# A change to a kernel

A Trainium2 kernel in raw Bass. Each change is traced through the code before it is run; then its result is given, and at the end why.

## The inputs

From the reference program:

~~~python
D_MODEL = 1024
BATCH = 1
SEQ = 2048
DEPTH = 1
MEM_LEN = 256
GLA_HEADS = 4
GLA_DK = D_MODEL // 16
GLA_DV = D_MODEL // 8
GLA_KW = GLA_HEADS * GLA_DK
GLA_WIDTH = GLA_HEADS * GLA_DV
GLA_GATE_RANK = 16
GLA_TAU = 16.0
GLA_CHUNK = 64
CONV_CH = D_MODEL // 4
CONV_WIDTH = 3
XA_HEADS = 4
XA_DH = D_MODEL // 16
XA_WIDTH = XA_HEADS * XA_DH
MIX_WIDTH = GLA_WIDTH + CONV_CH + XA_WIDTH
IN_SIZES = (GLA_KW, GLA_KW, GLA_WIDTH, GLA_WIDTH, GLA_GATE_RANK,
            CONV_CH, CONV_CH, CONV_CH, XA_WIDTH)
IN_COLS = sum(IN_SIZES)
D_FF = 4 * D_MODEL
LN_EPS = 1e-5
RMS_EPS = 1e-6
kernel_name = "hybrid_gla_shortconv_memxattn_deepnorm"
_drawn_inputs = setup_inputs
def setup_inputs(seed: int = 0) -> dict:
    key = jax.random.key(seed)
    ks = jax.random.split(key, 20)
    f32 = jnp.float32
    beta = (8.0 * DEPTH) ** -0.25
    def nrm(k, shape, scale):
        return jax.random.normal(k, shape, f32) * scale
    L = DEPTH
    return {
        "x": jax.random.normal(ks[0], (BATCH, SEQ, D_MODEL), f32),
        "mem": jax.random.normal(ks[1], (BATCH, MEM_LEN, D_MODEL), f32),
        "w_in": nrm(ks[2], (L, D_MODEL, IN_COLS), D_MODEL ** -0.5),
        "w_gate_up": nrm(ks[3], (L, GLA_GATE_RANK, GLA_KW), GLA_GATE_RANK ** -0.5),
        "b_gate": nrm(ks[4], (L, GLA_KW), 0.1),
        "conv_w": nrm(ks[5], (L, CONV_WIDTH, CONV_CH), CONV_WIDTH ** -0.5),
        "gla_norm_g": 1.0 + nrm(ks[6], (L, GLA_DV), 0.02),
        "w_mem_kv": nrm(ks[7], (L, D_MODEL, 2 * XA_WIDTH), D_MODEL ** -0.5),
        "w_out": nrm(ks[8], (L, MIX_WIDTH, D_MODEL), beta * MIX_WIDTH ** -0.5),
        "ln1_g": 1.0 + nrm(ks[9], (L, D_MODEL), 0.02),
        "ln1_b": nrm(ks[10], (L, D_MODEL), 0.02),
        "w_ff1": nrm(ks[11], (L, D_MODEL, D_FF), D_MODEL ** -0.5),
        "w_ff2": nrm(ks[12], (L, D_FF, D_MODEL), beta * D_FF ** -0.5),
        "ln2_g": 1.0 + nrm(ks[13], (L, D_MODEL), 0.02),
        "ln2_b": nrm(ks[14], (L, D_MODEL), 0.02),
    }
def setup_inputs(seed=0):
    import zlib
    import numpy as np
    out = dict(_drawn_inputs(seed))
    spreads = {}
    factors = {'b_gate': 6.1,
     'gla_norm_g': 22.899,
     'ln1_g': 2.734,
     'ln1_b': 2.766,
     'ln2_g': 7.522,
     'ln2_b': 7.883,
     'mem': 3.957,
     'w_mem_kv': 3.886}
    for name, (base, spread) in spreads.items():
        noise = np.random.default_rng([zlib.crc32(name.encode()), seed]).standard_normal(out[name].shape)
        drawn = base * np.exp(spread * noise) if base else spread * noise
        out[name] = __import__('jax').numpy.asarray(drawn.astype(out[name].dtype))
    for name, factor in factors.items():
        out[name] = (out[name] * factor).astype(out[name].dtype)
    return out
~~~

## The kernel

This version passes the check below. Parts that the changes do not touch are left out, as marked.

~~~python
from contextlib import ExitStack
import concourse.bass as bass
from concourse import mybir
F32 = mybir.dt.float32
F32R = mybir.dt.float32r
U8 = mybir.dt.uint8
ALU = mybir.AluOpType
ACT = mybir.ActivationFunctionType
AX_X = mybir.AxisListType.X
P = 128
BLK = 512
CH = 128
# ... lines 13 to 19 left out
RAW = 2
RING = 4
J_OUT_A, J_XQ, J_Q, J_OUT_B, J_K, J_C0, J_H0, J_V = 0, 4, 6, 8, 12, 14, 15, 16
# ... lines 23 to 42 left out
def hybrid_layer(nc, x, mem, w_in, w_gate_up, b_gate, conv_w, gla_norm_g, w_mem_kv, w_out,
                 ln1_g, ln1_b, w_ff1, w_ff2, ln2_g, ln2_b, normed, out):
    S, D = x.shape[1], x.shape[2]
    KT = D // P
    NBLK = S // BLK
# ... lines 48 to 51 left out
    assert (KT, NBLK, M, DFF) == (8, 4, 256, 4096)
    x_rows = x[0]
# ... lines 54 to 65 left out
    def slot_source(j):
        for half, j0 in ((0, J_OUT_A), (1, J_OUT_B)):
            if j0 <= j < j0 + 4:
                k = 2 * K_ORDER[j - j0]
                return wout_v[:, k:k + 2, 512 * half:512 * half + 512]
        if J_V <= j < J_V + 4:
            return win_v[:, 2 * (j - J_V):2 * (j - J_V) + 2, COL_V:COL_V + 512]
        return win_v[:, :, SLOT_COL[j]:SLOT_COL[j] + P]
    with ExitStack() as ctx:
        def sb(name, shape, dt=F32):
            return ctx.enter_context(nc.sbuf_tensor(name, shape, dt))
        def sem(name):
            return ctx.enter_context(nc.semaphore(name))
        raw = sb("raw", [P, RAW, 1024])
        w_hi = sb("w_hi", [P, RING, 1024], F32R)
        w_lo = sb("w_lo", [P, RING, 1024], F32R)
        ident = sb("ident", [P, P])
        eps_ln = sb("eps_ln", [P, 1])
# ... lines 84 to 87 left out
        ff = Shared()
        ff.g1_col = sb("g1_col", [P, KT])
        ff.b1_col = sb("b1_col", [P, KT])
        ff.stats = sb("f_stats", [P, NT, 2, 6])
        ff.mvar = sb("f_mvar", [P, NT, 2])
        ff.rstd = sb("f_rstd", [P, NT])
        ff.nmean = sb("f_nmean", [P, NT])
        ones = sb("ones", [P, P])
        few = sb("few", [P, 28])
        with ExitStack() as at_x_piece:
            mk_low = at_x_piece.enter_context(nc.sbuf_tensor("mk_low", [P, 2, M], F32R))
        x_piece = sb("x_piece", [P, 1024])
        with ExitStack() as expand:
            def expand_sb(name, shape, dt=F32):
                return expand.enter_context(nc.sbuf_tensor(name, shape, dt))
# ... lines 103 to 112 left out
            with ExitStack() as late:
                ff.x_hi = late.enter_context(nc.sbuf_tensor("x_hi", [P, 4, 7, 512], F32R))
                ff.x_lo = late.enter_context(nc.sbuf_tensor("x_lo", [P, 4, 7, 512], F32R))
            with ExitStack() as early:
                early.enter_context(nc.sbuf_tensor("x_hi_first", [P, 3, 7, 512], F32R))
                x_ops2 = early.enter_context(nc.sbuf_tensor("x_ops2", [P, 2048], F32))
                early.enter_context(nc.sbuf_tensor("x_hi_rest", [P, 1536], F32))
                early.enter_context(nc.sbuf_tensor("x_lo_first", [P, 3, 7, 512], F32R))
                early.enter_context(nc.sbuf_tensor("x_lo_part", [P, 1560], F32))
                x_piece2 = early.enter_context(nc.sbuf_tensor("x_piece2", [P, 1024], F32))
# ... lines 123 to 125 left out
        with ExitStack() as contract:
            def contract_sb(name, shape, dt=F32):
                return contract.enter_context(nc.sbuf_tensor(name, shape, dt))
            contract_sb("expand_part", [P, 12288 + 3072])
            with ExitStack() as at_acc0:
                ff.held_hi = at_acc0.enter_context(nc.sbuf_tensor("held_hi", [P, 4, 1024], F32R))
                ff.held_lo = at_acc0.enter_context(nc.sbuf_tensor("held_lo", [P, 4, 1024], F32R))
# ... lines 133 to 137 left out
        rows = sb("rows", [P, 4, D])
# ... lines 139 to 158 left out
        with ExitStack() as at_gin:
            xq_low = at_gin.enter_context(nc.sbuf_tensor("xq_low", [P, 2, BLK], F32R))
        gin = sb("gin", [P, 2, BLK])
        with ExitStack() as at_y_raw:
            lowT = at_y_raw.enter_context(nc.sbuf_tensor("lowT", [6 * RANK, BLK], F32R))[:, :]
# ... lines 164 to 184 left out
        main_banks = ctx.enter_context(nc.psum_tensor("main", [P, RING, 512], F32))
        main = [main_banks[:, i, :] for i in range(RING)]
        sc_banks = ctx.enter_context(nc.psum_tensor("sc", [P, 2, 512], F32))
        sc = [sc_banks[:, i, :] for i in range(2)]
# ... lines 189 to 194 stand in the diff
        sc_done = [sem(f"sc_done{i}") for i in range(2)]
# ... lines 196 to 198 left out
        x_landed = [sem(f"x_landed{i}") for i in range(4)]
        res_landed = [sem(f"res_landed{i}") for i in range(4)]
# ... lines 201 to 207 stand in the diff
        low_hi_done, low_split, gate_hi = sem("low_hi_done"), sem("low_split"), sem("gate_hi")
# ... lines 209 to 216 left out
        ff.banks, ff.main_banks, ff.sc_banks = [sc[0], sc[1], ob, aux], main_banks, sc_banks
        ff.main, ff.xg_banks = main, [[sc[0], sc[1]], [ob, aux]]
        ff.col_landed = sem("col_landed")
        ff.x_blocks_landed, ff.x_turned = sem("x_blocks_landed"), sem("x_turned")
        ff.x_piece_landed = [sem(f"x_piece_landed{i}") for i in range(2)]
        ff.xg_done, ff.x_evac, ff.x_sum = sem("xg_done"), sem("x_evac"), sem("x_sum")
        ff.x_hi_done, ff.x_lo_done = sem("x_hi_done"), sem("x_lo_done")
        ff.w1_landed = [sem(f"w1_landed{i}") for i in range(4)]
        ff.w_sum, ff.slot_used = sem("w_sum"), sem("slot_used")
        ff.sem, ff.raw, ff.w_hi, ff.w_lo, ff.ident, ff.eps_ln = sem, raw, w_hi, w_lo, ident, eps_ln
# ... lines 227 to 238 stand in the diff
            eng.wait_ge(aux_done, AUX_USES * NBLK)
        def slot_n(t, j):
            if isinstance(t, int) and t == 0 and j < 8:
                return j
            return 28 * t - 4 + j
        def turn(t, j):
# ... lines 245 to 254 stand in the diff
            return (t, j + 4) if j + 4 < 28 else (t + 1, j + 4 - 28)
        def level_view(tile, s):
            return tile.rearrange("p (n w) -> p n w", w=2 * s)
        class Steps:
            def __init__(self, eng, semaphore, base):
                self.eng, self.semaphore, self.base, self.count = eng, semaphore, base, 0
# ... lines 261 to 263 left out
            def settle(self):
                self.eng.wait_ge(self.semaphore, self.base + self.count)
        @block.sync
        def _(sp):
            def load(t, j, source):
# ... lines 269 to 275 stand in the diff
            for m in range(2):
                sp.dma_start(mem_rows[m], mem[0, P * m:P * m + P, :]).then_inc(mem_landed[m], 16)
            def load_kv(i):
                src = wkv_v[:, :, P * i:P * i + P] if i < 2 else wkv_v[:, 4 * (i - 2):4 * (i - 2) + 4, 256:512]
                sp.dma_start(kv_raw[i].rearrange("p (k n) -> p k n", k=src.shape[1]), src).then_inc(
                    raw_landed[i] if i < 2 else kv_landed[i - 2], 16)
            def load_first(j):
                sp.dma_start(rows[:, j, :], x_rows[P * j:P * j + P, :]).then_inc(first_landed[j], 16)
            load_kv(0)
            load_kv(1)
            load_first(0)
            load_kv(2)
# ... lines 288 to 290 left out
            load_first(3)
# ... lines 292 to 308 stand in the diff
            sp.dma_start(w1_block(ff.w_raw[2]), w1_source(w1_v, 0, 2)).then_inc(ff.w1_landed[2], 16)
        @block.gpsimd
        def _(pool):
# ... lines 312 to 319 left out
            for dst, src in ((low_raw, win_v[:, :, COL_LOW:COL_LOW + RANK]),
# ... lines 321 to 323 left out
                with nc.allow_non_contiguous_dma(reason="a few short rows, once"):
                    pool.dma_start(dst, src).then_inc(small_landed, 16)
            for c in range(2):
                with nc.allow_non_contiguous_dma(reason="a few short rows, once"):
# ... lines 328 to 346 left out
            def load_rows(t, j, landed):
                pool.nop(nofuse=True)
                pool.dma_start(rows[:, j, :], x_rows[bass.ds(BLK * t + P * j, P), :]).then_inc(landed[j], 16)
# ... lines 350 to 352 left out
            def store_normed(t, j):
# ... lines 354 to 367 stand in the diff
                    pool.wait_ge(stored[j], 16 * t)
# ... lines 369 to 373 left out
            for t in range(1, NBLK - 1):
                mixer_block(t, t + 1, x_landed)
# ... lines 376 to 385 left out
                pool.wait_ge(stored[j], 16 * NBLK)
# ... lines 387 to 392 stand in the diff
                    for k in range(4):
                        src = rows[:, j, P * (4 * b + k):P * (4 * b + k) + P]
                        ins = pe.transpose(sc[b][:, P * k:P * k + P], src, ident[:, :])
# ... lines 396 to 402 stand in the diff
                for k in (2 * q, 2 * q + 1):
                    ins = three(main[j % 4][:, :], hi[:, k, :], lo[:, k, :], xT_hi[:, k, :], xT_lo[:, k, :],
                                k == 0, k == KT - 1)
                if q == 3:
                    ins.then_inc(main_done, 1)
            def column_tile(t, j):
                for q in range(4):
                    column_quarter(t, j, q)
# ... lines 411 to 417 stand in the diff
                lo = w_lo[:, j % RING, :].rearrange("p (k n) -> p k n", k=2)
# ... lines 419 to 422 left out
                if i == 3:
                    ins.then_inc(main_done, 1)
                elif c == 3:
                    ins.then_inc(row_used, 1)
            def output_piece(t, j0, i, c):
                if j0 == J_OUT_A and c == 0:
# ... lines 429 to 438 left out
            def score(t, hp, c):
# ... lines 440 to 444 left out
                for l in range(7):
                    if l == 0:
                        k_side = kT[:, hp, tok]
                    elif l < 6:
# ... lines 449 to 507 left out
            def xattn_attend(t, j):
# ... lines 509 to 517 left out
                                            start=(m == 0), stop=(m == 1))
                ins.then_inc(ob_done, 1)
            def mixer_block(t, with_out):
                def x_transposes(j):
                    pe.wait_ge(x_landed[j], 16 * t)
                    transposes(SC_USES * t + SC_FIRST + SC_XT + j, j)
                if with_out:
                    for piece in range(16):
                        if piece in X_BEFORE:
                            x_transposes(X_BEFORE.index(piece))
                        output_piece(t, J_OUT_A, piece // 4, piece % 4)
# ... lines 529 to 542 left out
                out_fill = [lambda i=i, c=c: output_piece(t, J_OUT_B, i, c) for i in range(4) for c in range(4)]
# ... lines 544 to 594 left out
                assert done == 32
            def mem_transposes(m, banks):
                pe.wait_ge(mem_landed[m], 16)
                for b, bank in enumerate(banks):
                    for k in range(4):
                        src = mem_rows[m][:, P * (4 * b + k):P * (4 * b + k) + P]
                        ins = pe.transpose(bank[:, P * k:P * k + P], src, ident[:, :])
                    ins.then_inc(sc_done[b] if m == 0 else mem_done, 1)
            def block_transposes(j):
                pe.wait_ge(first_landed[j], 16)
                transposes(SC_FIRST + SC_XT + j, j)
            def keys(i):
                pe.wait_ge(lo_done, i + 1)
                for k in range(KT):
                    hi = w_hi[:, i, P * k:P * k + P]
                    lo = w_lo[:, i, P * k:P * k + P]
                    ins = three(main[i][:, 0:M], hi, lo, y_hi[:, k, 0:M], y_lo[:, k, 0:M], k == 0, k == KT - 1)
                ins.then_inc(main_done, 1)
            def values(i, m):
                pe.wait_ge(lo_done, 3 + i)
                for k in range(4):
                    tok = slice(P * m, P * m + P)
                    ins = three(main[2 + m][:, 0:256], y_hi[:, 4 * i + k, tok], y_lo[:, 4 * i + k, tok],
                                w_hi[:, 2 + i, 256 * k:256 * k + 256], w_lo[:, 2 + i, 256 * k:256 * k + 256],
                                i == 0 and k == 0, i == 1 and k == 3)
                if i == 1:
                    ins.then_inc(main_done, 1)
# ... lines 622 to 648 left out
            for piece in range(32):
# ... lines 650 to 656 left out
                elif piece == X_PIECES[1]:
                    pe.wait_ge(ob_free, OB_USES * NBLK)
# ... lines 659 to 679 stand in the diff
                if slot_n(t, j) in (2, 3):
                    act.wait_ge(kv_landed[j - 2], 16)
                    act.activation(w_hi[:, j, :], kv_raw[j], ACT.Copy).then_inc(hi_done, 1)
                    return
                act.wait_ge(raw_landed[j % RAW], 16 * (raw_turn(t, j) + 1))
# ... lines 685 to 691 stand in the diff
                act.wait_ge(sc_done[b], uses + 1)
                act.activation(xT_hi[:, 4 * b:4 * b + 4, P * j:P * j + P],
                               sc[b][:, :].rearrange("p (k n) -> p k n", k=4), ACT.Copy).then_inc(xt_hi_done, 1)
            def gate_in(t, i):
                if i < 2 and isinstance(t, int) and t == 0:
# ... lines 697 to 703 left out
            def y_part(t, i):
                if i < 2:
                    if not (isinstance(t, int) and t == 0):
                        tile_done(t, J_OUT_B + 3)
# ... lines 708 to 777 left out
            def normalise(t, c, steps):
# ... lines 779 to 785 left out
                act.activation(rows[:, c, :], rows[:, c, :], ACT.Identity, scale=rstd[:, c:c + 1],
                               bias=nmean[:, c:c + 1]).then_inc(ln_out, 1)
            def mixer_block(t, with_out, steps):
                if with_out:
                    for j in range(4):
                        for b in range(2):
                            xT_part(8 * t + 4 + 2 * j + b, SC_USES * t + SC_FIRST + SC_XT + j, b, j)
                        if j > 0:
                            next_split(t, J_OUT_A + j - 1)
                    next_split(t, J_OUT_A + 3)
# ... lines 796 to 798 left out
                if not with_out:
                    split(0, J_Q)
                    split(0, J_Q + 1)
# ... lines 802 to 808 left out
                for j in range(4):
# ... lines 810 to 822 left out
                    elif with_out:
                        next_split(t, J_OUT_B + j - 1)
                    elif j >= 2:
# ... lines 826 to 833 left out
                if with_out:
                    next_split(t, J_OUT_B + 3)
# ... lines 836 to 904 left out
            def keys_copy(i):
                act.wait_ge(main_done, i + 1)
                act.activation(mkT[:, i, :], main[i][:, 0:M], ACT.Copy).then_inc(mk_hi_ready, 1)
            def values_copy(m):
                act.wait_ge(main_done, 3 + m)
# ... lines 910 to 914 left out
            split(0, 0)
            split(0, 1)
            x_part(0)
            split(0, 2)
            keys_copy(0)
            split(0, 3)
# ... lines 921 to 928 left out
            split(0, 4)
            split(0, 5)
# ... lines 931 to 935 left out
            assert steps.count == ACT_STEPS_FIRST, steps.count
            for t in range(1, NBLK):
                steps = Steps(act, act_step, ACT_STEPS_FIRST + ACT_STEPS * (t - 1))
                mixer_block(t, True, steps)
# ... lines 940 to 961 stand in the diff
            x_evacuate(act, ff, 5)
# ... lines 963 to 974 left out
            ff.normalise_row = lambda c: normalise(NBLK, c, steps)
# ... lines 976 to 987 stand in the diff
                dve.wait_ge(xt_hi_done, n + 1)
# ... lines 989 to 1035 left out
            def mask_scores(t, hp, c, steps):
                use = SC_USES * t + SC_FIRST + SC_GLA + 4 * hp + c + 1
                if isinstance(t, int) and t == 0 and hp == 0 and c == 0:
# ... lines 1039 to 1110 left out
            def output_tile(t, j0, half, c):
# ... lines 1112 to 1114 left out
                dst = rows[:, c, 512 * half:512 * half + 512]
# ... lines 1116 to 1151 left out
            def mixer_block(t, with_out, steps):
# ... lines 1153 to 1171 left out
                for j in range(4):
# ... lines 1173 to 1181 left out
                    if j == 3 and with_out:
                        output_tile(t, J_OUT_B, 1, 2)
                        output_tile(t, J_OUT_B, 1, 3)
# ... lines 1185 to 1189 left out
                    elif with_out:
                        next_split(t, J_OUT_B + j - 1)
                    elif j >= 2:
                        next_split(t, J_K + j - 2)
                if with_out:
                    next_split(t, J_OUT_B + 3)
# ... lines 1196 to 1202 left out
                if with_out:
                    next_split(t, J_K + 1)
                    statistics(t, J_OUT_B, 0, steps)
                    statistics(t, J_OUT_B, 1, steps)
# ... lines 1207 to 1210 left out
                if with_out:
                    statistics(t, J_OUT_B, 2, steps)
                    statistics(t, J_OUT_B, 3, steps)
# ... lines 1214 to 1285 left out
            split(0, 0)
            split(0, 1)
            x_part(0)
            split(0, 2)
            split(0, 3)
# ... lines 1291 to 1303 left out
            split(0, 4)
            split(0, 5)
# ... lines 1306 to 1308 left out
            assert steps.count == DVE_STEPS_FIRST, steps.count
            for t in range(1, NBLK):
                steps = Steps(dve, dve_step, DVE_STEPS_FIRST + DVE_STEPS * (t - 1))
# ... lines 1312 to 1322 stand in the diff
            x_sums(dve, ff, 2)
            x_low(dve, ff, 2, 0)
# ... lines 1325 to 1337 stand in the diff
            x_sums(dve, ff, 5)
# ... lines 1339 to 1361 left out
HALF_CHUNKS, CHUNKS, PRODUCTS = 8, 16, 7
EXPAND_SLOTS = PRODUCTS * CHUNKS
# ... lines 1364 to 1367 left out
KF = 16
CONTRACT_SLOTS = PRODUCTS * KF
# ... lines 1370 to 1380 left out
LAST_HELD = 2 * CONTRACT_SLOTS - TAIL_K
# ... lines 1382 to 1390 left out
def load_x_piece(eng, ff, normed, q, at):
    dst = ff.x_piece_of[at][:, :].rearrange("p (k a j n) -> p k a j n", k=2, a=2, j=2)
    quarter, kt = q % 2, q // 2 % 4
    for k in range(2):
        t0 = 512 * k + 256 * quarter
        for j in range(2):
            src = normed[t0:t0 + 256, 512 * j + P * kt:512 * j + P * kt + P].rearrange("(a p) n -> p a n", p=P)
            eng.dma_start(dst[:, k, :, j, :], src).then_inc(ff.x_piece_landed[at], 16)
def load_x_blocks(eng, ff, normed, q):
    quarter, kt = q % 2, q // 2 % 4
    for i, (j, k) in enumerate(((0, 1), (0, 0), (1, 0), (1, 1))):
        t0, c0 = 1024 + 512 * k + 256 * quarter, 512 * j + P * kt
        for g in range(4):
            dst = ff.x_piece_of[0][32 * g:32 * g + 32, 256 * i:256 * i + 256].rearrange("p (b n) -> p b n", n=32)
            src = normed[t0:t0 + 256, c0 + 32 * g:c0 + 32 * g + 32].rearrange("(b p) n -> p b n", p=32)
            eng.dma_start(dst, src).then_inc(ff.x_blocks_landed, 16)
# ... lines 1407 to 1470 left out
def slot_tile(ff, m):
    if m >= EXPAND_SLOTS:
        return ff.w_raw[(m - EXPAND_SLOTS) % 4]
    return (ff.w_raw[0], ff.s14[:, :], ff.s2[:, :], ff.s14[:, :], ff.w_raw[1], ff.w_raw[2], ff.w_raw[3])[m % PRODUCTS]
def slot_place(ff, m):
    s = m - EXPAND_SLOTS
    if LAST_HELD <= s < LAST_HELD + 4:
        return ff.held_hi[:, s - LAST_HELD, :], ff.held_lo[:, s - LAST_HELD, :]
    n = ff.first_slot + m
    return ff.w_hi[:, n % RING, :], ff.w_lo[:, n % RING, :]
def slot_high(act, ff, m):
    chunk, o = m // PRODUCTS, m % PRODUCTS
    s = m - EXPAND_SLOTS
    if m >= EXPAND_SLOTS:
        act.wait_ge(ff.fb_landed[s % 4], 32 * (s // 4 + 1))
    elif o in (0, 5, 6):
# ... lines 1487 to 1490 left out
    if m < 3:
        act.wait_ge(ff.row_used, ROWS_USED_B + m)
    elif m == 3:
        act.wait_ge(ff.main_done, ff.first_slot)
    elif s >= LAST_HELD + 4:
        act.wait_ge(ff.slot_used, m - 7)
    elif s >= LAST_HELD:
# ... lines 1498 to 1501 left out
    act.activation(hi, slot_tile(ff, m), ACT.Copy).then_inc(ff.hi_done, 1)
def slot_sum(dve, ff, m):
    chunk, o = m // PRODUCTS, m % PRODUCTS
# ... lines 1505 to 1510 left out
    elif o == 2:
        if chunk == 0:
            dve.wait_ge(ff.row_used, ROWS_USED_B + 1)
# ... lines 1514 to 1516 left out
    elif o == 3:
# ... lines 1518 to 1520 left out
    elif o == 4:
        dve.tensor_tensor(b21, b11, b21, ALU.subtract).then_inc(ff.w_sum, 1)
# ... lines 1523 to 1529 stand in the diff
def feed_forward(nc, block, ff, w1_v, w2_rows, normed, out_rows, ln1_g, ln1_b, ln2_g, ln2_b, HALF, NT):
    sem, acc = ff.sem, ff.acc
    w_hi, w_lo, eps_ln = ff.w_hi, ff.w_lo, ff.eps_ln
    g1_row, b1_row, g2_row, b2_row = ff.g1_row, ff.b1_row, ff.g2_row, ff.b2_row
    stats, mvar, rstd, nmean = ff.stats, ff.mvar, ff.rstd, ff.nmean
# ... lines 1535 to 1541 stand in the diff
    ff.xop_stored = sem("xop_stored")
    x_back = [sem(f"x_back{i}") for i in range(3)]
# ... lines 1544 to 1546 left out
    ff.fb_landed = [sem(f"fb_landed{i}") for i in range(4)]
# ... lines 1548 to 1550 left out
    ff.out_stored = out_stored = [sem(f"out_stored{c}") for c in range(NT)]
# ... lines 1552 to 1574 left out
    def place(hf, p):
        return PRODUCTS * hf + SEQUENCE[hf].index(p)
    def product_done(hf, p):
        return EXPAND_SLOTS + KF * (place(hf, p) + 1)
    @block.sync
    def _(sp):
        def store(chunk, p):
            dst = ff.h_dram[chunk // HALF_CHUNKS, p, 2 * (chunk % HALF_CHUNKS):2 * (chunk % HALF_CHUNKS) + 2, :, :]
            sp.dma_start(dst.rearrange("f p n -> p f n"), h_tile[p][:, :, :]).then_inc(h_stored[p], 16)
# ... lines 1584 to 1592 stand in the diff
            if p in (1, 2, 4, 6):
                t = {1: 0, 2: 1, 4: 2, 6: 3}[p]
                if hf == 0:
                    sp.wait_ge(t_stored[k % 2], 64 * (k // 2 + 1))
                src = ff.t_dram[t, k, :, :]
            else:
                j, d = {0: (0, 0), 3: (1, 1), 5: (1, 0)}[p]
                src = w2_rows[row + 256 * j:row + 256 * j + P, 512 * d:512 * d + 512]
            sp.dma_start(dst[:, 512:1024], src).then_inc(landed, 16)
        for chunk in range(CHUNKS):
            if chunk > 0:
                sp.wait_ge(h_ready, 4 * chunk)
                store(chunk - 1, 5)
# ... lines 1606 to 1616 stand in the diff
                    sp.wait_ge(h_stored[p], 16 * HALF_CHUNKS)
                for k in range(4):
                    load(0, 0, k)
            ahead = chunk == CHUNKS - 1
            if ahead:
                load(0, 0, 4)
            sp.wait_ge(h_ready, 4 * chunk + 2)
            store(chunk, 6)
            if ahead:
                load(0, 0, 5)
            sp.wait_ge(hs_ready, 4 * chunk + 1)
            store(chunk, 1)
            sp.wait_ge(h_ready, 4 * chunk + 3)
            store(chunk, 0)
            if ahead:
                load(0, 0, 6)
            sp.wait_ge(hs_ready, 4 * chunk + 2)
            store(chunk, 2)
            sp.wait_ge(hs_ready, 4 * chunk + 3)
            store(chunk, 4)
            if ahead:
                load(0, 0, 7)
        sp.wait_ge(h_ready, 4 * CHUNKS)
        store(CHUNKS - 1, 5)
        sp.wait_ge(hs_ready, 4 * CHUNKS)
        store(CHUNKS - 1, 3)
        for hf in range(2):
            if hf == 1:
                for p in range(PRODUCTS):
                    sp.wait_ge(h_stored[p], 16 * CHUNKS)
            for p in SEQUENCE[hf]:
                for k in range(KF):
                    if hf == 0 and p == 0 and k < 8:
                        continue
                    load(hf, p, k)
        for c in range(TAIL, NT):
            for d in range(2):
                cols = slice(512 * d, 512 * d + 512)
                sp.wait_ge(tail_ready, 2 * (c - TAIL) + d + 1)
                sp.dma_start(out_rows[HALF + P * c:HALF + P * c + P, cols], acc[1][:, c, cols]).then_inc(tail_stored, 16)
        sp.wait_ge(tail_stored, 32 * (NT - TAIL))
    @block.gpsimd
    def _(pool):
        pool.wait_ge(ff.xg_done, 2 * X_STEPS)
        load_x_blocks(pool, ff, normed, X_STEPS)
        for chunk in range(HALF_CHUNKS):
# ... lines 1663 to 1686 left out
        for k in range(KF):
# ... lines 1688 to 1691 left out
            if k + 2 < KF:
# ... lines 1693 to 1695 left out
        def load_acc(hf, c, slots):
            pool.wait_ge(slot_used, EXPAND_SLOTS + slots)
            pool.dma_start(acc[hf][:, c, :], normed[HALF * hf + P * c:HALF * hf + P * c + P, :]
                           ).then_inc(acc_landed[hf][c], 16)
        pool.wait_ge(slot_used, EXPAND_SLOTS + 1)
        load_row(g1_row, ln1_g)
        pool.wait_ge(slot_used, EXPAND_SLOTS + 4)
# ... lines 1703 to 1705 left out
        for c in range(NT):
            load_acc(1, c, 2 * KF + 2 * c)
# ... lines 1708 to 1719 left out
    def _(pe):
        three = three_products(pe)
        def expand(chunk):
            a, b = pairs[chunk % 2], pairs[1 - chunk % 2]
            for o in range(PRODUCTS):
# ... lines 1725 to 1731 stand in the diff
                    pe.wait_ge(ff.x_lo_done, 2 * X_STEPS)
# ... lines 1733 to 1736 left out
                elif o == 1 and chunk == 0:
                    pe.wait_ge(ff.main_free[0], FIRST // 4)
                    pe.wait_ge(ff.main_free[1], FIRST // 4)
                elif o == 1:
                    pe.wait_ge(z21_read, chunk)
                elif o in (2, 3, 4):
                    pe.wait_ge(snap_done, 3 * chunk + o - 1)
                elif o in (5, 6):
                    pe.wait_ge(z_done, 3 * chunk + o - 4)
                hi = w_hi[:, n % RING, :].rearrange("p (k n) -> p k n", k=4)
                lo = w_lo[:, n % RING, :].rearrange("p (k n) -> p k n", k=4)
# ... lines 1748 to 1754 left out
        def piece(hf, p, k, t):
            hi, lo = slot_place(ff, EXPAND_SLOTS + KF * place(hf, p) + k)
            bank = groups[p % 2][t]
            tok = slice(P * t, P * t + P)
            return three(bank[:, :], hi[:, tok], lo[:, tok], hi[:, 512:1024], lo[:, 512:1024],
                         p in STARTS and k == 0, k == KF - 1, onto=p not in STARTS)
        def contract(hf, p):
            if hf == 0 and p == 0:
                pe.wait_ge(z_done, 3 * CHUNKS)
            elif hf == 0 and p == 1:
                pe.wait_ge(z21_read, CHUNKS)
                pe.wait_ge(ff.main_free[2], FIRST // 4)
                pe.wait_ge(ff.main_free[3], FIRST // 4)
            else:
                pe.wait_ge(fo_free, 4 * (place(hf, p) - 1))
            for k in range(KF):
                if hf == 1 and p == 4 and k >= KF - BY_TILE:
# ... lines 1772 to 1778 stand in the diff
                    ins = piece(hf, p, k, t)
                ins.then_inc(slot_used, 1)
        for chunk in range(CHUNKS):
            expand(chunk)
        for hf in range(2):
            for p in SEQUENCE[hf]:
# ... lines 1785 to 1791 stand in the diff
                            if t == 3:
                                ins.then_inc(slot_used, 1)
                        if t < 3:
                            ins.then_inc(by_tile, 1)
# ... lines 1796 to 1802 stand in the diff
    def _(act):
        def snapshot(chunk, i, src):
            tile, kept = ((z11, h_stored[0]), (z22, h_stored[6]), (z12, h_stored[4]))[i]
            act.wait_ge(slot_used, PRODUCTS * chunk + i + 1)
# ... lines 1807 to 1815 left out
        def x_back_high(r):
            raw, hi, lo = back_tile(r)
            act.wait_ge(x_back[r % 3], 16 * (r // 3 + 1))
            act.wait_ge(slot_used, PRODUCTS * (HALF_CHUNKS - 1) + r // 2 + 1)
# ... lines 1820 to 1825 left out
        for chunk in range(CHUNKS):
            a, b = pairs[chunk % 2], pairs[1 - chunk % 2]
            m = PRODUCTS * chunk + 4
            last = chunk == HALF_CHUNKS - 1
            def back(k):
                if chunk == HALF_CHUNKS and k < BACK_LATE:
                    k += PRODUCTS - BACK_LATE
                elif not last or k >= PRODUCTS - BACK_LATE:
# ... lines 1834 to 1864 left out
            act.wait_ge(slot_used, PRODUCTS * chunk + 7)
# ... lines 1866 to 1875 left out
        for s in range(2 * CONTRACT_SLOTS):
            hf, at, k = s // CONTRACT_SLOTS, s // KF % PRODUCTS, s % KF
            if s + 4 < 2 * CONTRACT_SLOTS:
                slot_high(act, ff, EXPAND_SLOTS + s + 4)
# ... lines 1880 to 1886 left out
    def _(dve):
# ... lines 1888 to 1900 left out
        def completed(chunk, i, src, tile):
            dve.wait_ge(slot_used, PRODUCTS * chunk + 4 + i)
            dve.wait_ge(snap_done, 3 * chunk + 3)
            dve.tensor_tensor(tile[:, :, :], src[:, :, :], tile[:, :, :], ALU.add).then_inc(z_done, 1)
        def kept(chunk, p):
            if chunk > 0:
                dve.wait_ge(h_stored[p], 16 * chunk)
            elif p in (1, 3):
# ... lines 1909 to 1928 left out
        def add(hf, p, t):
            c, d, dst = acc_tile(hf, p, t)
            dve.wait_ge(init_done, 16 * hf + INIT_ORDER.index((c, d)) + 1)
            if p in SAME_TILE[hf]:
                dve.wait_ge(fo_free, 4 * place(hf, SAME_TILE[hf][p]) + t + 1)
            bank = groups[p % 2][t]
            dve.tensor_tensor(dst, dst, bank[:, :], ALU.add).then_inc(fo_free, 1)
        for chunk in range(CHUNKS):
# ... lines 1937 to 2082 left out
def kernel(**inputs):
# ... lines 2084 to 2094 left out
    B, S, D = inputs["x"].shape
# ... lines 2096 to 2100 left out
~~~

## The check

Each version is built for the chip and then run in the instruction-level simulator with its race detector on. The run must end, and the outputs must be finite and agree with the reference within bounds. A version can fail by a data race, a semaphore race, a deadlock, NaN or inf, wrong values, a read of memory that it has not written, or a refusal by the build. The simulator fills memory that was never written with NaN and refuses most reads of bytes that still belong to an earlier tile.

## Change 1, to the kernel above

~~~diff
--- before.py
+++ after.py
@@ -189,6 +189,8 @@
         ob = ctx.enter_context(nc.psum_tensor("ob", [P, 512], F32))
         aux = ctx.enter_context(nc.psum_tensor("aux", [P, 512], F32))
         raw_landed = [sem(f"raw_landed{i}") for i in range(RAW)]
+        saved = [sem(f"saved{i}") for i in range(RING)]
+        loaded = [sem(f"loaded{i}") for i in range(RING)]
         hi_done, lo_done, row_used = sem("hi_done"), sem("lo_done"), sem("row_used")
         main_done = sem("main_done")
         main_free = [sem(f"main_free{i}") for i in range(RING)]
@@ -201,7 +203,7 @@
         stored = [sem(f"stored{i}") for i in range(4)]
         mem_landed = [sem(f"mem_landed{i}") for i in range(2)]
         kv_landed = [sem(f"kv_landed{i}") for i in range(2)]
-        first_landed = [sem(f"first_landed{i}") for i in range(4)]
+        first_landed = loaded
         mem_done, mem_free = sem("mem_done"), sem("mem_free")
         small_landed, const_done, const_step = sem("small_landed"), sem("const_done"), sem("const_step")
         xt_hi_done = sem("xt_hi_done")
@@ -227,12 +229,14 @@
         ff.hi_done, ff.lo_done, ff.row_used = hi_done, lo_done, row_used
         ff.main_free, ff.main_done, ff.stored = main_free, main_done, stored
         ff.first_slot = 28 * NBLK + 4
+        ff.first_split = 32
+        parts_dram = nc.dram_tensor("parts_dram", (28, 2, P, 1024), F32, kind="Internal").ap()
         ff.h_dram = nc.dram_tensor("h_dram", (2, 7, 16, P, 512), F32, kind="Internal").ap()
         ff.t_dram = nc.dram_tensor("t_dram", (4, 16, P, 512), F32, kind="Internal").ap()
         ff.xop_dram = nc.dram_tensor("xop_dram", (P, 4, 7, 512), F32, kind="Internal").ap()
         block = ctx.enter_context(nc.Block())
         def mixer_blocks_over(eng):
-            eng.wait_ge(lo_done, 28 * NBLK)
+            eng.wait_ge(lo_done, ff.first_split)
             eng.wait_ge(yhi_ready, 8 * NBLK)
             eng.wait_ge(y_ready, 8 * NBLK)
             eng.wait_ge(main_done, 28 * NBLK - 4)
@@ -245,10 +249,42 @@
             if isinstance(t, int) and t == 0 and j < 8:
                 return j // 4
             return 7 * t - 1 + j // 4
+        slots = [(0, j) for j in range(28) if not J_OUT_B <= j < J_OUT_B + 4]
+        slots += [(t, j) for t in range(1, NBLK) for j in range(28)] + [(NBLK, j) for j in range(8)]
+        split_n, saved_n, loaded_n = {}, {}, {}
+        stores, loads = [0] * RING, [0] * RING
+        for t, j in slots:
+            saved_n[t, j] = stores[j % RING]
+            if t == 0 or t == 1 and (j < 4 or J_OUT_B <= j < J_OUT_B + 4):
+                split_n[t, j] = len(split_n)
+                stores[j % RING] += 0 if t == 0 and j < 4 else 1
+            else:
+                loads[j % RING] += 1
+                loaded_n[t, j] = loads[j % RING]
+        assert len(split_n) == ff.first_split
         def raw_turn(t, j):
-            if isinstance(t, int) and t == 0 and j < 8:
+            if t == 0 and j < 8:
                 return j // RAW if j < RAW else j // RAW - 1
-            return (4 // RAW) * (7 * t - 1) + j // RAW - 1
+            return split_n[t, j] // RAW - 1
+        def weights_of(t, j):
+            return J_OUT_B + j - 4 if t == NBLK and j >= 4 else j
+        def reuse(eng, t, j):
+            if t == 0 and j < 16:
+                if 4 <= j < 8:
+                    eng.wait_ge(main_done, j - 3 if j < 6 else 4)
+                elif j >= 12:
+                    eng.wait_ge(main_done, slot_n(0, j - 8) + 1)
+                    eng.wait_ge(saved[j % RING], 32 * saved_n[t, j])
+                return
+            eng.wait_ge(saved[j % RING], 32 * saved_n[t, j])
+            p = j - 4
+            group = {0: 0, 8: 1, 16: 2}.get(p - p % 4)
+            if t == NBLK and p >= 4:
+                group = 1
+            if p < 0 or group is None or p % 4 == 3:
+                eng.wait_ge(main_done, slot_n(t, p) + 1)
+            else:
+                eng.wait_ge(row_used, 9 * t - 6 + 3 * group + p % 4 + 1)
         def following(t, j):
             if isinstance(t, int) and t == 0 and j < 8:
                 return 0, j + 8
@@ -269,7 +305,7 @@
                 if slot_n(t, j) in (4, 5):
                     sp.wait_ge(lo_done, slot_n(t, j) - 3)
                 else:
-                    sp.wait_ge(lo_done, slot_n(t, j) - RAW + 1)
+                    sp.wait_ge(lo_done, split_n[t, j] - RAW + 1)
                 shape = source.shape
                 dst = raw[:, j % RAW, :].rearrange("p (k n) -> p k n", k=shape[1])
                 sp.dma_start(dst, source).then_inc(raw_landed[j % RAW], 16)
@@ -292,17 +328,24 @@
             for j in range(J_XQ, 28):
                 if not J_OUT_B <= j < J_OUT_B + 4:
                     load(0, j, slot_source(j))
+            def load_parts(t, j):
+                reuse(sp, t, j)
+                for i in range(2):
+                    sp.dma_start((w_hi, w_lo)[i][:, j % RING, :].bitcast(F32), parts_dram[weights_of(t, j), i, :, :]
+                                 ).then_inc(loaded[j % RING], 16)
             for t in range(1, NBLK):
                 for j in range(28):
-                    load(t, j, slot_source(j))
-            for i in range(4):
-                load(NBLK, i, slot_source(J_OUT_A + i))
-            for i in range(4):
-                load(NBLK, 4 + i, slot_source(J_OUT_B + i))
-            sp.wait_ge(lo_done, ff.first_slot - 1)
+                    if (t, j) in split_n:
+                        load(t, j, slot_source(j))
+                    else:
+                        load_parts(t, j)
+            for j in range(4):
+                load_parts(NBLK, j)
+            sp.wait_ge(lo_done, ff.first_split)
             sp.dma_start(w1_block(ff.w_raw[0]), w1_source(w1_v, 0, 0)).then_inc(ff.w1_landed[0], 16)
-            sp.wait_ge(lo_done, ff.first_slot)
             sp.dma_start(w1_block(ff.w_raw[1]), w1_source(w1_v, 0, 1)).then_inc(ff.w1_landed[1], 16)
+            for j in range(4, 8):
+                load_parts(NBLK, j)
             sp.wait_ge(row_used, ROWS_USED_B)
             sp.dma_start(w1_block(ff.w_raw[3]), w1_source(w1_v, 0, 3)).then_inc(ff.w1_landed[3], 16)
             sp.wait_ge(row_used, ROWS_USED_B + 1)
@@ -354,14 +397,27 @@
                 pool.wait_ge(ln_out, 4 * (t - 1) + j + 1)
                 pool.nop(nofuse=True)
                 pool.dma_start(normed[bass.ds(BLK * (t - 1) + P * j, P), :], rows[:, j, :]).then_inc(stored[j], 16)
-            pool.wait_ge(main_done, 14)
+            def store_parts(t, j):
+                pool.wait_ge(lo_done, split_n[t, j] + 1)
+                for i in range(2):
+                    pool.dma_start(parts_dram[weights_of(t, j), i, :, :], (w_hi, w_lo)[i][:, j % RING, :].bitcast(F32)
+                                   ).then_inc(saved[j % RING], 16)
+            for j in (4, 5, 6, 7, 12, 13, 14, 15, 16, 17):
+                store_parts(0, j)
             for j in range(4):
                 transposed(0, j)
                 load_rows(1, j, x_landed)
+            for j in range(18, 28):
+                store_parts(0, j)
+            for j in range(4):
+                store_parts(1, J_OUT_A + j)
             def mixer_block(t, next_t, landed):
                 for j in range(4):
                     transposed(t, j)
                     load_rows(t - 1, j, res_landed)
+                if t == 1:
+                    for j in range(4):
+                        store_parts(1, J_OUT_B + j)
                 for j in range(4):
                     store_normed(t, j)
                 for j in range(4):
@@ -387,6 +443,11 @@
         @block.tensor
         def _(pe):
             three = three_products(pe)
+            def weights_ready(t, j):
+                if (t, j) in split_n:
+                    pe.wait_ge(lo_done, split_n[t, j] + 1)
+                else:
+                    pe.wait_ge(loaded[j % RING], 16 + 32 * loaded_n[t, j])
             def transposes(u_sc, j):
                 for b in range(2):
                     pe.wait_ge(sc_free[b], u_sc)
@@ -396,7 +457,7 @@
                     ins.then_inc(sc_done[b], 1)
             def column_quarter(t, j, q):
                 if q == 0:
-                    pe.wait_ge(lo_done, slot_n(t, j) + 1)
+                    weights_ready(t, j)
                     pe.wait_ge(main_free[j % 4], turn(t, j))
                 hi = w_hi[:, j % RING, :].rearrange("p (k n) -> p k n", k=KT)
                 lo = w_lo[:, j % RING, :].rearrange("p (k n) -> p k n", k=KT)
@@ -411,7 +472,7 @@
             def row_piece(t, j0, i, c, a_hi, a_lo, kt0):
                 j = j0 + i
                 if c == 0:
-                    pe.wait_ge(lo_done, slot_n(t, j) + 1)
+                    weights_ready(t, j)
                 if i == 0:
                     pe.wait_ge(main_free[c], turn(t, j0))
                 hi = w_hi[:, j % RING, :].rearrange("p (k n) -> p k n", k=2)
@@ -659,21 +720,6 @@
                     pe.wait_ge(aux_free, AUX_USES * NBLK)
                 if piece in X_PIECES:
                     x_transposes(pe, ff, X_PIECES.index(piece))
-        def reuse(eng, t, j):
-            if isinstance(t, int) and t == 0 and j < 16:
-                if 4 <= j < 8:
-                    eng.wait_ge(main_done, j - 3 if j < 6 else 4)
-                elif j >= 12:
-                    eng.wait_ge(main_done, slot_n(0, j - 8) + 1)
-                return
-            p = j - 4
-            group = {0: 0, 8: 1, 16: 2}.get(p - p % 4)
-            if isinstance(t, int) and t == NBLK and p >= 4:
-                group = 1
-            if p < 0 or group is None or p % 4 == 3:
-                eng.wait_ge(main_done, slot_n(t, p) + 1)
-            else:
-                eng.wait_ge(row_used, 9 * t - 6 + 3 * group + p % 4 + 1)
         @block.scalar
         def _(act):
             def split(t, j):
@@ -685,7 +731,8 @@
                 reuse(act, t, j)
                 act.activation(w_hi[:, j % RING, :], raw[:, j % RAW, :], ACT.Copy).then_inc(hi_done, 1)
             def next_split(t, j):
-                split(*following(t, j))
+                if following(t, j) in split_n:
+                    split(*following(t, j))
             def tile_done(t, j):
                 act.wait_ge(main_done, slot_n(t, j) + 1)
             def xT_part(n, uses, b, j):
@@ -940,22 +987,18 @@
                 assert steps.count == ACT_STEPS, steps.count
             steps = Steps(act, act_step, ACT_STEPS_FIRST + ACT_STEPS * (NBLK - 1))
             act.wait_ge(ff.col_landed, 32)
-            split(NBLK, 4)
             x_evacuate(act, ff, 0)
             x_high(act, ff, 0, 0)
             x_high(act, ff, 0, 1)
-            split(NBLK, 5)
             x_evacuate(act, ff, 1)
             x_high(act, ff, 1, 0)
             x_high(act, ff, 1, 1)
             x_evacuate(act, ff, 2)
-            split(NBLK, 6)
             x_high(act, ff, 2, 0)
             x_high(act, ff, 2, 1)
             x_evacuate(act, ff, 3)
             x_high(act, ff, 3, 0)
             x_high(act, ff, 3, 1)
-            split(NBLK, 7)
             x_evacuate(act, ff, 4)
             x_high(act, ff, 4, 0)
             x_high(act, ff, 4, 1)
@@ -976,12 +1019,13 @@
         @block.vector
         def _(dve):
             def split(t, j):
-                dve.wait_ge(hi_done, slot_n(t, j) + 1)
+                dve.wait_ge(hi_done, split_n[t, j] + 1)
                 src = kv_raw[j] if slot_n(t, j) in (2, 3) else raw[:, j % RAW, :]
                 dve.tensor_tensor(w_lo[:, j % RING, :], src, w_hi[:, j % RING, :].bitcast(F32),
                                   ALU.subtract).then_inc(lo_done, 1)
             def next_split(t, j):
-                split(*following(t, j))
+                if following(t, j) in split_n:
+                    split(*following(t, j))
             def tile_done(t, j):
                 dve.wait_ge(main_done, slot_n(t, j) + 1)
             def xT_part(n, b, j):
@@ -1312,11 +1356,9 @@
                 mixer_block(t, True, steps)
                 assert steps.count == DVE_STEPS, steps.count
             steps = Steps(dve, dve_step, DVE_STEPS_FIRST + DVE_STEPS * (NBLK - 1))
-            split(NBLK, 4)
             x_sums(dve, ff, 0)
             x_low(dve, ff, 0, 0)
             x_low(dve, ff, 0, 1)
-            split(NBLK, 5)
             x_sums(dve, ff, 1)
             x_low(dve, ff, 1, 0)
             x_low(dve, ff, 1, 1)
@@ -1325,13 +1367,11 @@
             x_low(dve, ff, 2, 1)
             output_tile(NBLK, 0, 0, 0)
             output_tile(NBLK, 0, 0, 1)
-            split(NBLK, 6)
             x_sums(dve, ff, 3)
             output_tile(NBLK, 0, 0, 2)
             output_tile(NBLK, 0, 0, 3)
             x_low(dve, ff, 3, 0)
             x_low(dve, ff, 3, 1)
-            split(NBLK, 7)
             x_sums(dve, ff, 4)
             x_low(dve, ff, 4, 0)
             x_low(dve, ff, 4, 1)
@@ -1523,7 +1563,7 @@
 def slot_low(dve, ff, m):
     s = m - EXPAND_SLOTS
     hi, lo = slot_place(ff, m)
-    dve.wait_ge(ff.hi_done, ff.first_slot + m + 1)
+    dve.wait_ge(ff.hi_done, ff.first_split + m + 1)
     if LAST_HELD <= s < LAST_HELD + 4:
         dve.wait_ge(ff.out_stored[4 + s - LAST_HELD], 16)
     dve.tensor_tensor(lo, slot_tile(ff, m), hi.bitcast(F32), ALU.subtract).then_inc(ff.lo_done, 1)
@@ -1535,7 +1575,7 @@
     z11, z22, z12, z21 = ff.z11, ff.z22, ff.z12, ff.z21
     h_s1, h_s2, h_s4 = ff.h_s1, ff.h_s2, ff.h_s4
     slot_used, lo_done, w_sum = ff.slot_used, ff.lo_done, ff.w_sum
-    FIRST = ff.first_slot
+    FIRST, SPLITS = ff.first_slot, ff.first_split
     snap_done, z_done, z21_read = sem("snap_done"), sem("z_done"), sem("z21_read")
     relu_step, h_ready, hs_ready = sem("relu_step"), sem("h_ready"), sem("hs_ready")
     h_stored = [sem(f"h_stored{i}") for i in range(PRODUCTS)]
@@ -1584,9 +1624,9 @@
         def load(hf, p, k):
             s = KF * place(hf, p) + k
             if s < 4:
-                sp.wait_ge(lo_done, FIRST + EXPAND_SLOTS - 2 + max(s - 1, 0))
+                sp.wait_ge(lo_done, SPLITS + EXPAND_SLOTS - 2 + max(s - 1, 0))
             else:
-                sp.wait_ge(lo_done, FIRST + EXPAND_SLOTS + s - 3)
+                sp.wait_ge(lo_done, SPLITS + EXPAND_SLOTS + s - 3)
             dst, landed = ff.w_raw[s % 4], ff.fb_landed[s % 4]
             sp.dma_start(dst[:, 0:512], ff.h_dram[hf, p, k, :, :]).then_inc(landed, 16)
             row = 512 * (k // 2) + P * (k % 2)
@@ -1606,11 +1646,11 @@
                 sp.wait_ge(hs_ready, 4 * chunk)
                 store(chunk - 1, 3)
             if chunk + 1 < CHUNKS:
-                sp.wait_ge(lo_done, FIRST + PRODUCTS * chunk + 5)
+                sp.wait_ge(lo_done, SPLITS + PRODUCTS * chunk + 5)
                 for b in range(2):
                     sp.dma_start(w1_block(ff.w_raw[b]), w1_source(w1_v, chunk + 1, b)).then_inc(ff.w1_landed[b], 16)
                 for b in range(2, 4):
-                    sp.wait_ge(lo_done, FIRST + PRODUCTS * chunk + 4 + b)
+                    sp.wait_ge(lo_done, SPLITS + PRODUCTS * chunk + 4 + b)
                     sp.dma_start(w1_block(ff.w_raw[b]), w1_source(w1_v, chunk + 1, b)).then_inc(ff.w1_landed[b], 16)
             else:
                 for p in range(PRODUCTS):
@@ -1725,7 +1765,7 @@
                 m = PRODUCTS * chunk + o
                 n = FIRST + m
                 on = b if o in (1, 3, 5) else a
-                pe.wait_ge(lo_done, n + 1)
+                pe.wait_ge(lo_done, SPLITS + m + 1)
                 if m == 0:
                     pe.wait_ge(ff.x_lo_done, 2 * X_STEPS - 1)
                 elif m == 1:
@@ -1772,7 +1812,7 @@
                     continue
                 if hf == 1 and p == 6 and k >= KF - TAIL_K:
                     continue
-                pe.wait_ge(lo_done, FIRST + EXPAND_SLOTS + KF * place(hf, p) + k + 1)
+                pe.wait_ge(lo_done, SPLITS + EXPAND_SLOTS + KF * place(hf, p) + k + 1)
                 for t in range(4):
                     if hf == 1 and p == 6 and k == 0:
                         pe.wait_ge(fo_free, 4 * place(hf, p) - 4 + t + 1)
@@ -1785,7 +1825,7 @@
                 contract(hf, p)
                 if hf == 1 and p == 4:
                     for k in range(KF - BY_TILE, KF):
-                        pe.wait_ge(lo_done, FIRST + EXPAND_SLOTS + KF * place(hf, p) + k + 1)
+                        pe.wait_ge(lo_done, SPLITS + EXPAND_SLOTS + KF * place(hf, p) + k + 1)
                     for t in range(4):
                         for k in range(KF - BY_TILE, KF):
                             ins = piece(hf, p, k, t)
@@ -1796,7 +1836,7 @@
         for t in range(4):
             for k in range(KF - TAIL_K, KF):
                 if t == 0:
-                    pe.wait_ge(lo_done, FIRST + EXPAND_SLOTS + CONTRACT_SLOTS + KF * 6 + k + 1)
+                    pe.wait_ge(lo_done, SPLITS + EXPAND_SLOTS + CONTRACT_SLOTS + KF * 6 + k + 1)
                 ins = piece(1, 6, k, t)
             ins.then_inc(fo_last, 1)
     @block.scalar
~~~

### Trace

1. The diff, hunk by hunk.
 - New semaphores `saved[4]` and `loaded[4]`. `first_landed` becomes another name for `loaded`.
 - `first_split = 32`, a DRAM tensor `parts_dram` (28, 2, P, 1024), and `mixer_blocks_over` now waits `lo_done` 32.
 - Tables `split_n`, `saved_n`, `loaded_n`; `raw_turn` rewritten; `reuse` moved out and given a `saved` wait.
 - SP: `load` counts by `split_n`; `load_parts` reloads `w_hi`/`w_lo` from DRAM; w1 loads are moved ahead of the last four reloads.
 - Pool: `store_parts` is added and `main_done` 14 is removed.
 - PE: `weights_ready`. ACT/DVE: `next_split` is conditional and `split(NBLK, 4..7)` is gone.
 - Feed-forward: every `lo_done`/`hi_done` base goes from FIRST to SPLITS.

2. Numbers of the tables. Block 0 gives j 0..7 and 12..27, 24 splits. Then (1,0..3) are 24..27 and (1,8..11) are 28..31, so 32 in all and the assertion holds. `slot_n(0,12)` is 8 and `split_n` is 8; `slot_n(1,0)` is 24 and so is `split_n`. They part only at (1,8): slot 32, split 28. Plain waits such as `lo_done, i + 1` in `keys` keep their meaning.

3. Does the raw ring still count? Old `raw_turn(0,12)` was 2·(-1)+6-1 = 3; the new one is 8//2-1 = 3. For (1,8) it is 28//2-1 = 13, after (1,2) with 12. Parity of `split_n` equals that of j for 8, 24 and 28, so `raw_landed[j % RAW]` counts one per turn. `load(1,8)` waits `lo_done` 27, which means split 26, (1,2), the former holder of raw[0], is finished. Closed.

4. Can a store still be reading a ring slot when it is overwritten? Ring 0 runs (0,0), (0,4), (0,12), (0,16), (0,20), (0,24), (1,0), (1,4)... `saved_n` is 0 for (0,4), where (0,0) is not stored, 1 for (0,12), 2 for (0,16), 6 for (1,4). `reuse` waits 32 times that, and each store adds two increments of 16. The early return for 4 <= j < 8 omits it where it is 0. The store of (0,12) cannot be issued before its split, which waited `saved[0]` 32, so no two stores' increments mix under one threshold. The Trainium skill's warning on two DMAs sharing a semaphore concerns intermediate counts; here every wait is for the full total of what was issued. Closed.

5. Are the DRAM bytes written before they are read? Weights 4..7 and 12..27 come from block 0, 0..3 from (1,0..3), 8..11 from (1,8..11). `load_parts(1,4)` waits `saved[0]` 192, which includes weight 4. `load_parts(2,8)` waits a count including (1,8). For (NBLK,4), `weights_of` gives 8, also ring 0. All 28 entries are written under the name and semaphore that the reader waits on.

6. `loaded` with its alias. `load_first(j)` adds 16, and PE waits 16 in `block_transposes`. The first reload on ring 0 is (1,4), `loaded_n` 1, and PE waits 16 + 32 = 48, the whole total. The next reload on ring 0, (1,12), waits `row_used` for (1,8), which PE reaches after using (1,4). `load_parts(1,4)` itself waits `row_used` 9-6+0+0+1 = 4, long after PE's wait on `first_landed`. No threshold can be met by different increments.

7. Are the overwritten slots free of PE? p = 0: `row_used` 4; p = 3: `main_done` `slot_n(1,3)+1` = 28, after all four c pieces. (4,0): p = -4, `main_done` 28·4-4-4+1 = 105, which is tile (3,24). (4,4): `row_used` 31. The DVE read of `w_hi` precedes `lo_done`, which PE waited on, so it is ordered transitively. ACT's split of (1,8) waits `main_done` for (1,4), which PE computed after the reload landed.

8. Deadlock over the in-order queues.
 - Pool stores (0,4..7), (0,12..17), then does `transposed(0, j)` and `load_rows(1, j)`, then stores (0,18..27). Split (0,22) needs the store of (0,18), behind `transposed(0, ·)`, whose source is the block-0 transposes that precede the column tiles.
 - `load_parts(1,4)` needs the store of (1,0), placed before the pool's `mixer_block(1)`.
 - The stores of (1,8..11) follow `transposed(1, ·)` and the residual loads. Those need the OUT_A pieces of block 1, which use splits 24..27 already stored.
 - SP's `load(1,8)` sits behind `load_parts(1,7)`, needing `main_done` 28, earlier than the `main_done` that ACT's split of (1,8) waits for. `load_parts(1,12)` waits for the store of (1,8), which waits `lo_done` 29.
 No cycle appears.

9. Removed `pool.wait_ge(main_done, 14)`. Its immediate printed followers are `transposed(0, j)` and `load_rows(1, j)`, writing `rows[:, j]`. Block 0's printed reads of `rows` are PE transposes, and the residual is reloaded. The store of (0,17) still waits `lo_done` 14, whose split waited `main_done` 10. The body of `transposed` is left out.

10. `mixer_blocks_over` at `lo_done` 32 is met in block 1. What did 112 protect? Splits write `w_lo` and read `raw`; the printed w1 load into `w_raw[0]` and `[1]` has its own `lo_done` 32, after the last split's raw read. `yhi_ready`, `y_ready`, `main_done` 108 and the `aux_done` wait remain for the others. Users of the overlaid buffers are partly left out.

11. Feed-forward counts. `slot_low` waits `hi_done` 32+m+1, PE waits `lo_done` SPLITS+m+1, and SP's loads use SPLITS. Chunk 0: `first_split + 5` releases raw b = 0, 1 as before. `first_slot` 116 still sets ring position and `main_done`, which are counts of PE work, unchanged. `slot_high` for m < 3 waits `row_used`, m = 3 `main_done` 116. Consistent.

12. Legality. Both DMA sides are F32 through `bitcast`, so there is no cast on SP; the skill says a float32r destination would cast, and that is avoided. The reloaded bits are those that ACT and DVE rounded. Whether the builder objects to a matmul operand last written by DMA, the Trainium skill does not say. Net four more semaphores; the total cannot be formed.

13. Forecast: the riskiest access is the reload of `w_hi`/`w_lo` over a slot used by PE and by a store. It is closed by `reuse(sp, t, j)` with its `saved` and `main_done`/`row_used` waits, and the read by `16 + 32 * loaded_n`. Remaining risk lies in the weaker `mixer_blocks_over` and a builder rule on F32R. A pass is expected.

Verdict before the run: it passes the check (chance of passing: 77 in 100).

### Result

The version passed the check. It also gave the right result on a Trainium2 chip.

## Why change 1 passed

A near version read memory that it had not written, or went out of bounds:

~~~text
RuntimeError: Attempt to read data for sbuf tensor w_hi_bits (id: 7) accessed memory that's potentially conflicting with
  - w_hi (line 76, 
~~~

From that version to this one (the hunks that bear on the fault; 5 others are left out):

~~~diff
--- before.py
+++ after.py
@@ -78,6 +78,4 @@
             return ctx.enter_context(nc.semaphore(name))
         raw = sb("raw", [P, RAW, 1024])
-        with ExitStack() as at_w:
-            w_bits = [at_w.enter_context(nc.sbuf_tensor(name, [P, RING, 1024], F32)) for name in ("w_hi_bits", "w_lo_bits")]
         w_hi = sb("w_hi", [P, RING, 1024], F32R)
         w_lo = sb("w_lo", [P, RING, 1024], F32R)
@@ -333,5 +332,5 @@
                 reuse(sp, t, j)
                 for i in range(2):
-                    sp.dma_start(w_bits[i][:, j % RING, :], parts_dram[weights_of(t, j), i, :, :]
+                    sp.dma_start((w_hi, w_lo)[i][:, j % RING, :].bitcast(F32), parts_dram[weights_of(t, j), i, :, :]
                                  ).then_inc(loaded[j % RING], 16)
             for t in range(1, NBLK):
@@ -402,5 +401,5 @@
                 pool.wait_ge(lo_done, split_n[t, j] + 1)
                 for i in range(2):
-                    pool.dma_start(parts_dram[weights_of(t, j), i, :, :], w_bits[i][:, j % RING, :]
+                    pool.dma_start(parts_dram[weights_of(t, j), i, :, :], (w_hi, w_lo)[i][:, j % RING, :].bitcast(F32)
                                    ).then_inc(saved[j % RING], 16)
             for j in (4, 5, 6, 7, 12, 13, 14, 15, 16, 17):
~~~

The riskiest place is the spill and reload of the split weights. ACT and DVE write ring slots as `w_hi` and `w_lo`, Pool stores them to `parts_dram`, and SP brings them back for PE. The store reads `(w_hi, w_lo)[i][:, j % RING, :].bitcast(F32)`, so the bytes are read under the tensor that wrote them, and both DMA sides are F32.

The near version read `w_bits[i]` instead, a separate tensor named `w_hi_bits`/`w_lo_bits`, declared on an exited `ExitStack` just before `w_hi`. Its message is a refused read of `w_hi_bits` conflicting with `w_hi`. The only printed read of that name is the Pool store, so the first `store_parts` likely met it. The rule comes from the message and the stated check: the simulator refuses most reads of bytes belonging to another tile.

Order is kept by counts. `store_parts` waits `lo_done` at `split_n[t, j] + 1`. `reuse` waits `saved[j % RING]` at `32 * saved_n[t, j]`: 192 for (1,4) on ring 0, six stores of two DMAs each, together with `row_used` 4. PE then waits `16 + 32 * loaded_n[t, j]`, 48 for that slot, because `first_landed = loaded` already put 16 there. The `saved` and `loaded` waits are each the full total issued so far on their semaphore.

The trace in hindsight. Recounting confirms 32 splits, `saved_n` 6 for (1,4), waits of 192 and 48, `main_done` 105 and `row_used` 31.

Steps 4 to 7 carried the forecast, by closing the slot, DRAM and `loaded` counts, but the hunks printed for the near version change none of those counts, so they do not separate it from this one. Step 12 came to the line the near version lacked, but took `bitcast` only as avoiding a cast; whether the store reads `w_hi` bytes under their own name was not asked. Step 5 asked about the name for DRAM only.

The pass settles step 12's doubt for this reload of matmul operands from `parts_dram`, and, for this check, the weaker `mixer_blocks_over` of step 10. Steps 8, 9 and 10 rest partly on left-out lines: the body of `transposed` and the users of overlaid buffers.

To carry over. When a change spills an on-chip buffer to DRAM and reloads it, check that the DMA names the tensor that wrote the bytes rather than an overlaid alias, and that each wait on a DMA's semaphore counts every increment up to the one it needs, including those made under an alias of that semaphore, and cannot be met by different increments.
